# A change to a kernel

A Trainium2 kernel in Tile. Each change is traced through the code before it is run; then its result is given, and at the end why.

## The inputs

From the reference program:

~~~python
D_MODEL = 1024
BATCH = 1
SEQ = 512
DEPTH = 1
D_MIX = D_MODEL
N_MIXERS = 4
GROUP_W = D_MIX // N_MIXERS
HEAD_DIM = 64
N_HEADS_G = GROUP_W // HEAD_DIM
SSD_STATE = 128
SSD_CONV = 4
SSD_CHUNK = 128
RWKV_DECAY_LORA = 32
RWKV_A_LORA = 32
RWKV_GATE_LORA = 64
RWKV_GN_EPS = 64e-5
GLA_DK = GROUP_W // 2
GLA_HEAD_K = GLA_DK // N_HEADS_G
GLA_GATE_LORA = 16
GLA_GATE_TAU = 16.0
GLA_CHUNK = 64
MLSTM_CONV = 4
MLSTM_CHUNK = 64
N_EXPERTS = 32
TOP_K = 4
D_EXPERT = D_MODEL
SWIGLU_LIMIT = 7.0
SWIGLU_ALPHA = 1.702
EXPERT_BLOCK = 128
PLE_DIM = 256
DEEPNORM_ALPHA = (2 * DEPTH) ** 0.25
DEEPNORM_BETA = (8 * DEPTH) ** -0.25
LN_EPS = 1e-5
NORM_EPS = 1e-5
SSD_SPLITS = (GROUP_W, GROUP_W, SSD_STATE, SSD_STATE, N_HEADS_G)
RWKV_SPLITS = (GROUP_W, GROUP_W, GROUP_W, RWKV_DECAY_LORA, RWKV_A_LORA, RWKV_GATE_LORA)
GLA_SPLITS = (GLA_DK, GLA_DK, GROUP_W, GLA_GATE_LORA, GROUP_W)
MLSTM_SPLITS = (GROUP_W, GROUP_W, GROUP_W, N_HEADS_G, N_HEADS_G, GROUP_W)
~~~

The reference program's inputs, by name, type and shape:

~~~text
x: float32 [1, 512, 1024]
p: float32 [1, 1, 512, 256]
w_in: float32 [1, 1024, 3484]
w_out: float32 [1, 1024, 1024]
ln1_g: float32 [1, 1024]
ln1_b: float32 [1, 1024]
ssd_conv_w: float32 [1, 4, 512]
ssd_conv_b: float32 [1, 512]
ssd_a_log: float32 [1, 4]
ssd_dt_bias: float32 [1, 4]
ssd_d: float32 [1, 4]
ssd_norm_g: float32 [1, 256]
rwkv_mu: float32 [1, 896]
rwkv_w0: float32 [1, 256]
rwkv_w_up: float32 [1, 32, 256]
rwkv_a0: float32 [1, 256]
rwkv_a_up: float32 [1, 32, 256]
rwkv_g_up: float32 [1, 64, 256]
rwkv_k_k: float32 [1, 256]
rwkv_k_a: float32 [1, 256]
rwkv_r_k: float32 [1, 4, 64]
rwkv_ln_g: float32 [1, 256]
rwkv_ln_b: float32 [1, 256]
gla_gate_up: float32 [1, 16, 128]
gla_gate_b: float32 [1, 128]
gla_norm_g: float32 [1, 256]
mlstm_conv_w: float32 [1, 4, 512]
mlstm_conv_b: float32 [1, 512]
mlstm_i_b: float32 [1, 4]
mlstm_f_b: float32 [1, 4]
mlstm_norm_g: float32 [1, 256]
router_w: float32 [1, 1024, 32]
router_b: float32 [1, 32]
exp_w_gu: float32 [1, 32, 1024, 2048]
exp_b_gu: float32 [1, 32, 2048]
exp_w_down: float32 [1, 32, 1024, 1024]
exp_b_down: float32 [1, 32, 1024]
ple_gate_w: float32 [1, 1024, 1024]
ple_proj: float32 [1, 256, 1024]
ln2_g: float32 [1, 1024]
ln2_b: float32 [1, 1024]
~~~

## The kernel

This version passes the check below. Parts that the changes do not touch are left out, as marked.

~~~python
import math
from contextlib import ExitStack
import concourse.bass as bass
import concourse.tile as tile
from concourse import mybir
from concourse._compat import with_exitstack
F32 = mybir.dt.float32
F32R = mybir.dt.float32r
BF = mybir.dt.bfloat16
I32 = mybir.dt.int32
U32 = mybir.dt.uint32
AF = mybir.ActivationFunctionType
ALU = mybir.AluOpType
PSUM = bass.MemoryType.PSUM
DRAM = bass.MemoryType.DRAM
ALPHA = 2.0 ** 0.25
T = 512
D = 1024
E = 32
# ... lines 20 to 34 stand in the diff
BI = {n: i for i, n in enumerate(BLOCKS)}
GROUPS = ["sz", "go", "mv", "gv", "mo"]
GI = {n: i for i, n in enumerate(GROUPS)}
PV = {}
def _pv(name, n):
    PV[name] = (sum(w for _, w in PV.values()), n)
for _n, _w in (("mu", 7), ("w0", 2), ("a0", 2), ("kk", 2), ("ka", 2), ("rk", 2), ("lng", 2), ("lnb", 2),
               ("scw", 16), ("scb", 4), ("ggb", 1), ("mcw", 16), ("mcb", 4)):
    _pv(_n, _w)
NPV = sum(w for _, w in PV.values())
@with_exitstack
def tile_hybrid_trunk(ctx: ExitStack, tc: tile.TileContext, A, out, dbg=None):
    nc = tc.nc
    v, s, g, pe, sy = nc.vector, nc.scalar, nc.gpsimd, nc.tensor, nc.sync
    const = ctx.enter_context(tc.tile_pool(name="const", bufs=1))
    dram = ctx.enter_context(tc.tile_pool(name="dram", bufs=1, space=DRAM))
    ident = const.tile([128, 128], F32, name="ident")
    g.memset(ident, 1.0)
    g.affine_select(out=ident, in_=ident, compare_op=ALU.is_equal, fill=0.0, base=0,
# ... lines 54 to 57 left out
    g.affine_select(out=tri, in_=ones, compare_op=ALU.is_ge, fill=0.0, base=0,
# ... lines 59 to 63 left out
    R = {
        "rankm": const.tile([128, NT, E], F32, name="rankm"),
        "aux": const.tile([128, NT, E, 5], BF, name="aux"),
        "cnt": const.tile([128, E], F32, name="cnt"),
        "biasd": dram.tile([96, 3 * D], BF, name="biasd"),
        "sel": const.tile([96, E], BF, name="sel"),
# ... lines 70 to 73 left out
    rbp = ctx.enter_context(tc.tile_pool(name="rbp", bufs=1, side="right"))
# ... lines 75 to 79 left out
def _rsqrt(nc, pool, y, x, scale, eps, name):
    v = nc.vector
    z, a = pool.tile(y.shape, F32, name=name + "z"), pool.tile(y.shape, F32, name=name + "a")
    yi = y.bitcast(I32)
    if y.shape[-1] == 1:
# ... lines 85 to 87 left out
        for _ in range(3):
# ... lines 89 to 94 left out
    for _ in range(3):
# ... lines 96 to 98 left out
def mixers(tc, nc, A, rbp, dram, mix, ctx, ident, ones, tri, x1d, accd, R, dbg):
    v, s, g, pe, sy = nc.vector, nc.scalar, nc.gpsimd, nc.tensor, nc.sync
    mp = mix.enter_context(tc.tile_pool(name="mp", bufs=1))
    wk = mix.enter_context(tc.tile_pool(name="wk", bufs=1))
    wq = mix.enter_context(tc.tile_pool(name="wq", bufs=1))
    early = ExitStack()
# ... lines 105 to 112 stand in the diff
        pe.matmul(o, l, r, start=start, stop=stop, **kw)
    def flat(t):
        return t.rearrange("p a b -> p (a b)")
    W2 = [128, 2, 512]
    def split(src, shape, name, hi="wh", lo="wl", raw="wr"):
        w = tl(raw, shape, name)
        sy.dma_start(w, src)
        wh, wl = tl(hi, shape, name + "h", F32R), tl(lo, shape, name + "l", F32R)
        s.activation(wh, w, AF.Copy)
        v.tensor_sub(wl, w, wh.bitcast(F32))
        return wh, wl
    def wsplit(i):
        return split(A["wA"][i], [128, KT, 128], "w")
    def warm(n):
        p = ps("m", "warm")
        for _ in range(n):
            mm(p, wt[:, 0:128], wt)
    wt = mp.tile([128, 512], BF, name="wt")
    v.memset(wt, 0.0)
    warm(OPT["wm"][0])
    w0 = wsplit(0)
    x2 = [split(A["xT"][:, 2 * h:2 * h + 2], W2, f"x{h}", "xh", "xh", "zb") for h in range(4)]
    xh, xl = [x[0] for x in x2], [x[1] for x in x2]
# ... lines 136 to 178 left out
    def proj(name):
        i = BI[name]
        wh, wl = w0 if i == 0 else wsplit(i)
# ... lines 182 to 190 left out
    def projt(name):
        i = GI[name]
        w = [split(A["wT"][i, h], [128, 4, 256], "w") for h in range(2)]
        for c in range(NT):
            tk = slice(128 * c, 128 * c + 128)
# ... lines 196 to 203 left out
    def finish_tm(name, k, i, y, tag, pt="m"):
# ... lines 205 to 207 left out
        tk = slice(128 * i, 128 * i + 128)
# ... lines 209 to 214 left out
        if dbg is not None and name in dbg:
# ... lines 216 to 219 left out
        s.activation(dst, p, AF.Copy, scale=omu[:, i:i + 1])
        v.scalar_tensor_tensor(dst[:, 1:], p[:, :511], P("mu", i), dst[:, 1:], op0=ALU.mult, op1=ALU.add)
    HP = [(j, p, slice(64 * p, 64 * p + 64)) for j in range(2) for p in range(2)]
    def rwkv():
        lo = tl("rc", [128, 512], "lo")
# ... lines 225 to 228 left out
        sgw, aa, gg = tl("rb", W2, "sgw"), tl("rb", W2, "aa"), tl("rb", W2, "gg")
# ... lines 230 to 246 left out
        v.tensor_scalar(sgw, sgw, 1.0, None, op0=ALU.add)
        cs = tl("zb", W2, "cs")
        v.tensor_tensor_scan(flat(cs), flat(ris), flat(sgw), 0.0, op0=ALU.mult, op1=ALU.add)
        v.tensor_sub(sgw, cs, sgw)
        ep, em, eex = tl("rb", W2, "ep"), tl("rb", W2, "em"), sgw
        s.activation(ep, cs, AF.Exp, scale=-C0 / 2)
        s.activation(em, cs, AF.Exp, scale=C0 / 2)
        s.activation(eex, sgw, AF.Exp, scale=-C0 / 2)
        kkn, rn, kp = tl("zb", W2, "kkn"), tl("zb", W2, "rn"), tl("rb", W2, "kp")
# ... lines 256 to 264 left out
        v.scalar_tensor_tensor(kp, kp, 1.0, rk_, op0=ALU.add, op1=ALU.mult)
# ... lines 266 to 270 left out
        v.scalar_tensor_tensor(aa, aa, 1.0, kkn, op0=ALU.add, op1=ALU.mult)
# ... lines 272 to 279 left out
            v.scalar_tensor_tensor(rr_[:, j], rr_[:, j], P("rk", j), kp[:, j], op0=ALU.mult, op1=ALU.mult)
# ... lines 281 to 298 left out
        rv_ = tl("rb", W2, "rv")
        for j in range(2):
            shift_mix(proj(f"rv{j}"), 4 + j, rv_[:, j])
# ... lines 302 to 307 left out
        Lx = tl("rb", [128, 32, 32], "Lx")
        for q in range(2):
            sy.dma_start(flat(Lx[64 * q:64 * q + 64]), gd.rearrange("d i c h s u -> (d i c h) (s u)"))
        g.memset(flat(Lx)[:, 0:1024:33], 1.0)
        Tx, pr = tl("rc", [128, 16, 32], "Tx"), tl("rc", [128, 16, 32], "prod")
        iu = tl("rc", [128, 16, 32], "iu", I32)
        g.iota(iu, pattern=[[-1, 16], [1, 32]], base=0, channel_multiplier=0)
        for q in range(2):
            v.tensor_scalar(Tx[64 * q:64 * q + 64], iu[64 * q:64 * q + 64], 16 * q, None, op0=ALU.is_equal)
        for k in range(30, -1, -1):
            n = 32 - k
            v.tensor_tensor(pr[:, :, 0:n], Tx[:, :, k:], Lx[:, k:k + 1, k:].to_broadcast([128, 16, n]), op=ALU.mult)
            v.tensor_reduce(Tx[:, :, k], pr[:, :, 0:n], axis=mybir.AxisListType.X, op=ALU.add)
        Tn = tl("rc", [128, 32, 16], "Tn")
        v.tensor_copy(Tn, Tx.rearrange("p t u -> p u t"))
# ... lines 323 to 329 stand in the diff
        for n in range(2):
            g.memset(Tt[n][96:128, :, 0:32], 0.0)
            for d in range(2):
                for q in range(2):
                    o = 32 * d + 16 * q
                    sy.dma_start(Tt[n][64 + 32 * d:96 + 32 * d, :, o:o + 16],
                                 td[1][q, d, 16 * n:16 * n + 16].rearrange("b (u t) -> u b t", t=16))
        for n in range(2):
            p_ = ps("r", "Q").rearrange("p (b t) -> p b t", t=32)
            for b in range(16):
                i, cc, h = 2 * n + b // 8, b // 4 % 2, b % 4
                mm(p_[96:128, b], G[i][64:96, cc, h, 1, 32:64], AQ[64:96, 16 * n + b], tile_position=(64, 96))
            s.activation(AQ[96:128, 16 * n:16 * n + 16], p_[96:128], AF.Copy)
            p_ = ps("r", "Z").rearrange("p (b t) -> p b t", t=32)
            for b in range(16):
                mm(p_[64:96, b], AQ[96:128, 16 * n + b], Tt[n][96:128, b, 32:64], tile_position=(96, 64))
# ... lines 346 to 349 left out
        def turned(c):
            tk = slice(64 * c, 64 * c + 64)
            KT_, VU = tl("rd", [128, 256], "KT"), tl("rd", [128, 4, 64], "VU")
# ... lines 353 to 360 left out
        for c in range(8):
# ... lines 362 to 367 left out
            pw = ps("r", "WO")
# ... lines 369 to 392 left out
            for h in range(4):
                mm(pw[0:64, 64 * h:64 * h + 64], G[i][64:128, cc, h, 0], VU[64:128, h], start=False, stop=(h == 3),
                   skip_group_check=True, tile_position=(64, 0))
            if cc == 0:
                on = tl("rd", [128, 4, 64], "on")
            s.activation(on[64 * cc:64 * cc + 64].rearrange("p a b -> p (a b)"), pw[0:64, 0:256], AF.Copy)
            if cc == 0:
                continue
            mu = mp.tile([128, 3, 4], F32, name=f"rmu{i}")
            sq = tl("rd", [128, 4, 64], "osq")
# ... lines 403 to 408 left out
            rsqrt(mu[:, 2], mu[:, 1], 1.0 / 64, 64e-5, f"rw{i}")
            v.tensor_tensor(on, on, b4(mu[:, 2]), op=ALU.mult)
            t2 = slice(128 * i, 128 * i + 128)
# ... lines 412 to 427 stand in the diff
        p = proj(name)
        t, th = t or tl("zc", [128, 512], "c_" + name), tl("rc" if t else "mc", [128, 512], "th")
        s.activation(t, p, AF.Identity, scale=H(w, 4 * i + 3), bias=H(b, i))
        for d in (1, 2, 3):
            if name in OPT["conv"]:
                q = tl("mc", [128, 512], "tap")
                s.activation(q[:, d:], p[:, :512 - d], AF.Copy, scale=H(w, 4 * i + 3 - d))
# ... lines 435 to 440 left out
    Z = {}
# ... lines 442 to 445 left out
    def group(name, fn, tag="zb"):
        t_ = Z[name] = tl(tag, [128, NT, 256], "z_" + name)
        for i, p in enumerate(projt(name)):
            if fn == "value":
                s.activation(t_[:, i], p, AF.Copy)
# ... lines 451 to 495 left out
    def wide(src, name, tag="mc"):
# ... lines 497 to 512 left out
    def ssd():
# ... lines 514 to 530 left out
        for c in range(NT):
            tk = slice(128 * c, 128 * c + 128)
# ... lines 533 to 570 left out
            if c:
                yo = tl("md", [128, 256], "yo")
# ... lines 573 to 575 left out
            sq, sr = tl("md", [128, 256], "sq"), mp.tile([128, 2], F32, name=f"srs{c}")
# ... lines 577 to 580 left out
    def mlstm():
        mq, mk, vm = Z["mq"], Z["mk"], Z["mv"]
# ... lines 583 to 592 left out
        for i in reversed(range(NT)):
# ... lines 594 to 604 left out
            hs = lambda h: (slice(64 * (h % 2), 64 * (h % 2) + 64), h // 2)
# ... lines 606 to 625 left out
            rd = mp.tile([128, 5, 4], F32, name=f"rd{i}")
# ... lines 627 to 641 left out
            (v if i in OPT["gm"] else g).tensor_mul(y, y, gv[:, 3])
            finish_tm("y_mlstm", 6, i, y, "rb", "o")
    def gla():
# ... lines 645 to 676 left out
        for c in range(NT):
            tk = slice(128 * c, 128 * c + 128)
# ... lines 679 to 681 left out
            at = tl("mc", [128, 4, 128], "at")
# ... lines 683 to 734 left out
    def residual():
# ... lines 736 to 741 left out
        L["rb"] = mp.tile([128, E], F32, name="rb")
# ... lines 743 to 745 left out
        L["rwg"] = tl("md", [128, KT, E], "rwg")
# ... lines 747 to 753 left out
        v.tensor_add(L["rb"], L["rb"], p[:, 0:E])
        s.activation(L["rs"], p[:, E:2 * E], AF.Copy)
        for i in range(NT):
            xt.append(tl("xh", [128, D], f"xt{i}"))
            sy.dma_start(xt[i], A["xt"][:, i])
            s.activation(xt[i], xt[i], AF.Copy, scale=ALPHA)
    def mixed(p, i, kq, w, first, last):
        tk = slice(128 * i, 128 * i + 128)
        for kk in range(2):
            for y, u in ((0, 0), (1, 0), (0, 1)):
                mm(p, Y[kq][y][:, kk, tk], w[u][:, kk], start=(first and kk + y + u == 0), stop=(last and kk + u == 2))
    def added(p, i, h, total=None):
        hs = slice(512 * h, 512 * h + 512)
        if total is None:
            v.tensor_add(xt[i][:, hs], xt[i][:, hs], p)
        else:
# ... lines 770 to 793 stand in the diff
    def outproj():
        for h in range(2):
            banks = {}
            for n, kqs in enumerate(((2, 1), (0,))):
                w = [wout(h, kq) for kq in kqs]
                ahead(OPT["pf"].get((n, h), 0))
                for i in reversed(range(NT)):
                    if n == 0:
                        banks[i] = ps("pr"[i % 2], "mix")
                    for kq, u in zip(kqs, w):
                        mixed(banks[i], i, kq, u, kq == 2, kq == 0 and not (h == 1 and OPT["hold"]))
                    if n == 1 and not (h == 1 and OPT["hold"]):
# ... lines 806 to 827 left out
    def apply1(i):
        for h in range(2):
            y, hs = xt[i][:, 512 * h:512 * h + 512], slice(512 * h, 512 * h + 512)
# ... lines 831 to 847 left out
    def router(i):
        lgt, oh = L["lgt"], R["oh"]
        xT = tl("xh", [128, KT, 128], "xT")
# ... lines 851 to 859 left out
        v.scalar_tensor_tensor(lgt[:, i], lgt[:, i], rs[:, i, 0:1], L["rb"], op0=ALU.mult, op1=ALU.add)
# ... lines 861 to 895 left out
    R["ring2"] = ctx.enter_context(tc.tile_pool(name="ring2", bufs=RING2, side="right"))
# ... lines 897 to 919 left out
def ranked(nc, R, p, mskb, order=lambda m: m):
# ... lines 921 to 930 left out
def moe(ctx, tc, nc, A, ident, rbp, R, x1d, accd, ovt, ove, out, dbg):
    v, s, g, pe, sy = nc.vector, nc.scalar, nc.gpsimd, nc.tensor, nc.sync
    ring2, bias = R["ring2"], R["bias"]
    xp = ctx.enter_context(tc.tile_pool(name="xp", bufs=1))
    xg = [xp.tile([128, D], F32, name=f"xg{i}", tag=f"xg{i}") for i in range(XG)]
    g.memset(xg[0], 0.0)
    ep = ctx.enter_context(tc.tile_pool(name="ep", bufs=1))
    hp = ctx.enter_context(tc.tile_pool(name="hp", bufs=1))
    dp = ctx.enter_context(tc.tile_pool(name="dp", bufs=2))
    R["pools"]["r3"] = ctx.enter_context(tc.tile_pool(name="ring3", bufs=RING3))
    tp = ctx.enter_context(tc.tile_pool(name="tp", bufs=1))
    R["pools"]["pp"] = tp
    ppt = []
    pp = ctx.enter_context(tc.tile_pool(name="pp", bufs=1, space=PSUM))
    def bank(tag, name):
        return pp.tile([128, 512], F32, name=name, tag=tag, bufs={"tr": 2, "gu": 3, "dn": 3}[tag])
# ... lines 947 to 953 left out
    def onehots(e, pool):
        n = GROUPS_OF[e]
        pt = pool.tile([128, NT, 128 * NS], BF, name="pt")
# ... lines 957 to 960 left out
    def picked(e, pt, rhs, n, tokens, quarters):
        p = bank("tr", "tr")
        ns, m = GROUPS_OF[e], None
        if quarters:
            for s_ in range(ns):
                for i in range(NT):
                    m = ordered(pe.matmul(p[:, 8 * s_:8 * s_ + n], pt[:, i, s_:128 * ns:ns], rhs(i), start=(s_ == 0 and i == 0),
                                          stop=(s_ == ns - 1 and i == NT - 1), skip_group_check=True))
        x = None
        if tokens:
            for i in range(NT):
                m = ordered(pe.matmul(p[0:32 * ns, 32:34], pt[:, i, 0:32 * ns], rhs(i)[:, 0:2], start=(not quarters and i == 0),
# ... lines 973 to 984 left out
            v.tensor_add(gate[:, e, 0:ns], t[:, 0:ns], d[:, 0:ns, 4])
        return m, x
    state = {"pin": False}
# ... lines 988 to 996 stand in the diff
    def ordered(m):
        if state["pin"]:
            tc.keep_in_program_order(m)
        return m
# ... lines 1001 to 1003 left out
    eid, eii = ep.tile([128, E], F32, name="eid"), ep.tile([128, E], I32, name="eii")
    sel2, marks = ep.tile([96, E], BF, name="sel2"), ep.tile([128, NT, E], BF, name="marks")
    def listed():
        n = 32 * (NS - 1)
        R["iotas"][NS - 1] = ep.tile([128, 4, n], BF, name="iotas2")
        g.tensor_copy(R["iotas"][NS - 1], R["iota"][:, None, 0:n].to_broadcast([128, 4, n]))
        e32, add = R["e32"], dict(axis=mybir.AxisListType.X, op=ALU.add)
        row = lambda t: t[:, None].to_broadcast([128, E, E])
        col = lambda t: t[:, :, None].to_broadcast([128, E, E])
        R["oh2"] = ep.tile([128, NT, 4, E], BF, name="oh2")
        key, pos, pk = (ep.tile([128, n], F32, name=x) for n, x in ((E, "key"), (E, "pos"), (4 * NT, "pk")))
        v.scalar_tensor_tensor(key, R["cnt"], 32.0, e32, op0=ALU.mult, op1=ALU.subtract)
        for e in range(2):
            v.memset(key[:, e:e + 1], 1e6 - 1e5 * e)
        big = lambda: dp.tile([128, E, E], BF, name="big", bufs=1)
        t = big()
        v.tensor_tensor(t, row(key), col(key), op=ALU.is_gt)
# ... lines 1021 to 1055 left out
    def load(e):
        n = 32 * GROUPS_OF[e]
        return g.indirect_dma_start(out=xg[TURN.index(e) % XG][0:n], out_offset=None, in_=x1d,
                                    in_offset=bass.IndirectOffsetOnAxis(ap=ixt[0:n, e:e + 1], axis=0),
                                    bounds_check=T - 1, oob_is_err=False).ins
    ring, kept, waits, place = [], {}, {}, {}
    def unit(tag_of, src):
        if R["pre"]:
            ring.append(R["pre"].pop(0))
            return True
        tag, n = R["peek"]()
        old = waits.get((tag, n))
        if old is not None and not kept[old]:
            return False
        w = R["raw"]()
        if isinstance(src, tuple):
# ... lines 1072 to 1090 stand in the diff
    def pump():
        while len(ring) < len(srcs) and unit(None, srcs[len(ring)]):
            pass
    for i in range(len(srcs)):
        kept[i] = False
    def used(i):
        kept[i] = True
        pump()
    def turned(sources, name):
        p = bank("tr", "tr")
        out = []
        for n, src in enumerate(sources):
            for j in range(2):
                ordered(pe.transpose(p[:, 256 * n + 128 * j:256 * n + 128 * j + 128], src[:, 128 * j:128 * j + 128], ident))
        for n, nm in enumerate(name):
            t = hp.tile([128, 2, 128], F32, name=nm, tag="h", bufs=2 * NS)
            s.activation(t.rearrange("p a b -> p (a b)"), p[:, 256 * n:256 * n + 256], AF.Copy)
            out.append(t)
        return out
    def tokens(j):
        n = 32 * GROUPS_OF[TURN[j]]
        t = hp.tile([128, KT, 96], F32, name="x", tag="x", bufs=2)
        for h in range(2):
            p = bank("tr", "tr")
            for k in range(4):
                c = 512 * h + 128 * k
                ordered(pe.transpose(p[:, n * k:n * k + n], xg[j % XG][0:n, c:c + 128], ident[0:n, 0:n]))
            s.activation(t[:, 4 * h:4 * h + 4, 0:n], p[:, 0:4 * n].rearrange("p (k n) -> p k n", k=4), AF.Copy)
        return t
    def opened(e, tag, o, w):
        p = bank(tag, tag)
        sel = (R["sel"] if e < 2 else sel2)[:, TURN[e]:TURN[e] + 1].to_broadcast([96, 32])
        for c in range(4):
            with tc.issue_after(mm0) if e == 0 else ExitStack():
                ordered(pe.matmul(p[32 * c:32 * c + 32, 0:w], sel, bias[:, o + w * c:o + w * c + w], start=True, stop=False,
                                  tile_position=(0, 32 * c)))
        return p
# ... lines 1128 to 1148 stand in the diff
        v.tensor_scalar(a, p[:, 0:256], 7.0, None, op0=ALU.min)
        s.activation(c, a, AF.Sigmoid, scale=1.702)
        v.tensor_scalar(b, p[:, 256:512], 7.0, -7.0, op0=ALU.min, op1=ALU.max)
        v.scalar_tensor_tensor(b, b, 1.0, a, op0=ALU.add, op1=ALU.mult)
        v.tensor_mul(b, b, c)
        return b
    def put(e, s_, p):
        y = dp.tile([128, 256], F32, name="y", bufs=4)
        r = TURN[e]
        last = s.activation(y, p[:, 0:256], AF.Copy, scale=gate[:, r, s_:s_ + 1]).ins
        x = g.indirect_dma_start(out=accq, out_offset=bass.IndirectOffsetOnAxis(ap=ixs[:, r, s_:s_ + 1], axis=0),
                                          in_=y, in_offset=None, compute_op=ALU.add, bounds_check=4 * T - 1,
                                          oob_is_err=False).ins
        if s_ == 0:
            added.append([])
        if e:
            for o in added[-1]:
                tc.declare_no_dep(x, o, reason="groups of one expert's slots hold different tokens, so they add to different rows")
            for o in added[-2]:
                behind(x, o)
        added[-1].append(x)
        return last
    def behind(x, o):
# ... lines 1172 to 1189 stand in the diff
        cap, over = (ep.tile([128, E], F32, name=n) for n in ("ocap", "over"))
        v.memset(cap[:, 0:BIG], 32.0 * NS)
        v.memset(cap[:, BIG:E], 32.0 * NS - 32)
        v.tensor_sub(over, R["cnt"], cap)
# ... lines 1194 to 1196 left out
        on = ep.tile([128, 4 * E], F32, name="oon")
        v.memset(on, 1.0)
        v.tensor_tensor_scan(f2(pos), on, f2(fl), 0.0, op0=ALU.mult, op1=ALU.add)
        tot = ep.tile([128, 1], I32, name="otot")
# ... lines 1201 to 1203 left out
        tab = ep.tile([128, E + 2], F32, name="otab")
# ... lines 1205 to 1220 left out
    def overflow(then):
        with tc.tile_pool(name="ov", bufs=1) as ov:
            n = nc.values_load(tot[0:1, 0:1], min_val=0, max_val=24)
            with tc.For_i(0, n, 1) as j:
                e = nc.values_load(row[0:1, bass.ds(j, 1)], engines=[mybir.EngineType.SP], min_val=0, max_val=E - 1)
                tab = ov.tile([128, E + 2], F32, name="tab")
                sy.dma_start(tab, ovt[bass.ds(j, 1)].to_broadcast([128, E + 2]))
                w32 = ov.tile([128, NT, E], F32, name="w32")
                rk = ov.tile([128, NT, 4], F32, name="rk")
                oneh = tab[:, None, 0:E].to_broadcast([128, NT, E])
                v.tensor_tensor(w32, R["rankm"], oneh, op=ALU.mult)
                v.tensor_reduce(rk[:, :, 0], w32, axis=mybir.AxisListType.X, op=ALU.add)
                v.tensor_scalar(rk[:, :, 0], rk[:, :, 0], tab[:, E:E + 1], None, op0=ALU.subtract)
                for q in range(3):
                    v.tensor_tensor(w32, R["aux"][:, :, :, 2 + q], oneh, op=ALU.mult)
                    v.tensor_reduce(rk[:, :, 1 + q], w32, axis=mybir.AxisListType.X, op=ALU.add)
                ax = ov.tile([128, NT, 5], BF, name="ax")
                v.tensor_copy(ax[:, :, 0:2], R["auxi"])
                v.tensor_copy(ax[:, :, 2:5], rk[:, :, 1:4])
                pt = ov.tile([128, NT, 128], BF, name="pt")
                p = bank("tr", "tr")
                for i in range(NT):
                    v.tensor_scalar(pt[:, i], R["iota"], rk[:, i, 0:1], None, op0=ALU.is_equal)
                    pe.matmul(p[:, 0:5], pt[:, i], ax[:, i], start=(i == 0), stop=(i == NT - 1))
                d = ov.tile([128, 8], F32, name="d")
                gi_ = ov.tile([128, 1], I32, name="gi")
                v.tensor_copy(d[:, 0:5], p[:, 0:5])
# ... lines 1248 to 1255 stand in the diff
                                     in_offset=bass.IndirectOffsetOnAxis(ap=gi_, axis=0),
                                     bounds_check=T - 1, oob_is_err=False)
                def turn_(src, n, name):
                    t = big(name).rearrange("p (k t) -> p k t", t=128)
                    for h in range(n // 4):
                        p = bank("tr", "tr")
                        for k in range(4):
                            pe.transpose(p[:, 128 * k:128 * k + 128], src[:, 512 * h + 128 * k:512 * h + 128 * k + 128],
                                         ident)
                        v.tensor_copy(t[:, 4 * h:4 * h + 4].rearrange("p a b -> p (a b)"), p)
                    return t
# ... lines 1267 to 1273 stand in the diff
                    sy.dma_start(bb, A["bias"][bass.ds(e, 1), o:o + D].to_broadcast([128, D]))
                    for i in range(2):
                        t = view(bb, i)
                        v.tensor_add(t, t, ps[i].rearrange("p (c n) -> p c n", n=256))
# ... lines 1278 to 1280 left out
                xT = turn_(x, KT, "xT")
                act = big("act")
                for h in range(2):
                    ps = [bank("gu", f"gu{i}") for i in range(2)]
                    gl = product(ps, xT, range(h, 16, 2), gl_, D * h)
# ... lines 1286 to 1292 left out
                hT = turn_(act, KT, "hT")
                ps = [bank("dn", f"dn{i}") for i in range(2)]
                y = product(ps, hT, range(16, 24), dn_, 2 * D)
                v.tensor_scalar(y, y, d[:, 3:4], None, op0=ALU.mult)
                g.indirect_dma_start(out=accd, out_offset=bass.IndirectOffsetOnAxis(ap=gi_, axis=0),
# ... lines 1298 to 1302 left out
    xT = tokens(0)
# ... lines 1304 to 1308 left out
    for j in range(E):
        r, more = TURN[j], j + 1 < E
        ns = GROUPS_OF[r]
        act, hT, nxt = [], [], None
# ... lines 1313 to 1335 left out
        if j == OPT["em"]:
            embed(2, "dn")
        hT.extend(turned(act[:ns - 1], ["h"] * (ns - 1)))
        if more and j:
            nxt = tokens(j + 1)
        hT.extend(turned(act[ns - 1:], ["h"]))
        pd = []
        for g_ in range(ns):
            pd.append(opened(j, "dn", 2048, 256))
            down(pd[g_], j, hT[g_], range(3), g_ == ns - 1)
        for k in range(3, KT):
            for g_ in range(ns):
                down(pd[g_], j, hT[g_], [k], g_ == ns - 1)
        if j == OPT["em"]:
            embed(3, "gu")
        if more and not j:
            nxt = tokens(j + 1)
        for g_ in range(ns):
            last = put(j, g_, pd[g_])
        xT = nxt
# ... lines 1356 to 1362 stand in the diff
                pe.transpose(p[:, 128 * k:128 * k + 128], src[:, 512 * h + 128 * k:512 * h + 128 * k + 128], ident)
            p = p.rearrange("p (k t) -> p k t", t=128)
            s.activation(hi[:, 4 * h:4 * h + 4], p, AF.Copy, scale=ALPHA)
            v.scalar_tensor_tensor(lo[:, 4 * h:4 * h + 4], p, ALPHA, hi[:, 4 * h:4 * h + 4].bitcast(F32), op0=ALU.mult,
                                   op1=ALU.subtract)
        return hi, lo
    with tc.issue_after(last):
        gateweights()
    p = bank("gu", "warm")
    for _ in range(32):
        tc.keep_in_program_order(pe.matmul(p, R["iota"], R["oh"].rearrange("p i a e -> p (i a e)"), start=True, stop=True))
    tl = ctx.enter_context(tc.tile_pool(name="tl", bufs=1))
    l2 = []
# ... lines 1376 to 1382 stand in the diff
                    for o in added[-1]:
                        behind(hl, o)
            if dbg is not None and "acc" in dbg:
                sy.dma_start(dbg["acc"][128 * i:128 * i + 128], hs[i])
        if not l2:
            l2.extend(xp.tile([128, D], F32, name=n, tag=f"xg{i}") for i, n in enumerate(("l2g", "l2b")))
            for t_, n in zip(l2, ("ln2_g", "ln2_b")):
                with tc.issue_after(hl):
                    sy.dma_start(t_, A[n].to_broadcast([128, D]))
        for i in range(NT):
            hT = transposed(hs[i])
            cuts = [slice(0, 512), slice(512, D)] if i < NT - 1 else [slice(0, 512), slice(512, 768), slice(768, D)]
            st = tl.tile([128, 3, 6], F32, name="st", bufs=2)
            q = None
            for h, n in enumerate(cuts):
                w = n.stop - n.start
                p = bank("gu", "gu")[:, :w]
                with tc.issue_after(q) if i and h else ExitStack():
                    for k in range(KT):
                        (xh, xl), (wh, wl) = [t[:, k] for t in hT], [t[:, n] for t in wg[k]]
                        pe.matmul(p, xh, wh, start=(k == 0), stop=False)
                        pe.matmul(p, xl, wh, start=False, stop=False)
                        q = pe.matmul(p, xh, wl, start=False, stop=(k == KT - 1)).ins
                a = dp.tile([128, 512], F32, name="sg", tag="gs"[h % 2] + "t", bufs=1)[:, :w]
# ... lines 1407 to 1426 left out
def _lay_out(inp, experts=True):
# ... lines 1428 to 1446 left out
    wa = np.stack([small if n == "small" else w[:, cols[n]:cols[n] + 128] for n in BLOCKS])
    r["wA"] = wa.reshape(len(BLOCKS), KT, 128, 128).transpose(0, 2, 1, 3)
    wt = np.stack([w[:, cols[n]:cols[n] + 256] for n in GROUPS])
    r["wT"] = wt.reshape(len(GROUPS), 2, 4, 128, 256).transpose(0, 1, 3, 2, 4)
    r["gv"] = np.concatenate([np.repeat(a["ssd_d"][0], 64), a["ssd_norm_g"][0], a["gla_norm_g"][0],
                              a["mlstm_norm_g"][0]])[None]
    f = lambda z, n: z.reshape(n, 128).T
    pv = [f(a["rwkv_mu"][0], 7), f(a["rwkv_w0"][0], 2), f(a["rwkv_a0"][0], 2), f(a["rwkv_k_k"][0], 2),
          f(a["rwkv_k_a"][0], 2), f(a["rwkv_r_k"][0].reshape(-1), 2), f(a["rwkv_ln_g"][0], 2),
          f(a["rwkv_ln_b"][0], 2),
          a["ssd_conv_w"][0].reshape(4, 4, 128).transpose(2, 1, 0).reshape(128, 16), f(a["ssd_conv_b"][0], 4),
          f(a["gla_gate_b"][0], 1),
          a["mlstm_conv_w"][0].reshape(4, 4, 128).transpose(2, 1, 0).reshape(128, 16), f(a["mlstm_conv_b"][0], 4)]
    r["pv"] = np.concatenate(pv, 1)
    assert r["pv"].shape[1] == NPV
    r["tv"] = np.broadcast_to(np.concatenate([a["ssd_dt_bias"][0], a["ssd_a_log"][0], a["mlstm_f_b"][0],
                                              a["mlstm_i_b"][0]]), (128, 16))
    r["up"] = np.concatenate([a["rwkv_w_up"][0], a["rwkv_a_up"][0], a["rwkv_g_up"][0]], 0)
    r["gup"] = a["gla_gate_up"][0]
    r["wO"] = a["w_out"][0].reshape(4, 2, 128, 2, 512).transpose(3, 0, 2, 1, 4)
    r["rw"] = a["router_w"][0].reshape(KT, 128, E).transpose(1, 0, 2)
    for o, n in (("rb", "router_b"), ("ln1_g", "ln1_g"), ("ln1_b", "ln1_b"), ("ln2_g", "ln2_g"), ("ln2_b", "ln2_b")):
        r[o] = a[n]
# ... lines 1470 to 1481 stand in the diff
    import concourse.bacc as _bacc
    import concourse.tile as _tile
    from concourse import mybir as _mybir
    from concourse.bass_utils import run_bass_kernel_spmd as _run
    nc = _bacc.Bacc("TRN2", target_bir_lowering=False, num_devices=1)
    arrays, A = {}, {}
    for name, a in _lay_out({n: inputs[n] for n in _INS}).items():
        arrays[f"in_{name}_dram"] = a
        A[name] = nc.dram_tensor(f"in_{name}_dram", a.shape, _mybir.dt.from_np(a.dtype), kind="ExternalInput").ap()
    outs = []
    for i, (shape, dtype) in enumerate(_OUTS):
        dt = _mybir.dt.from_np(_np.dtype(dtype))
        outs.append(nc.dram_tensor(f"out_{i}_dram", shape, dt, kind="ExternalOutput").ap())
    with _tile.TileContext(nc, schedule_with_timeline_sim=True) as tc:
        tile_hybrid_trunk(tc, A, *outs)
    r = _run(nc, [arrays], core_ids=[0])
    return r.results[0]["out_0_dram"]
~~~

## The check

Each version is built for the chip and then run in the instruction-level simulator with its race detector on. The run must end, and the outputs must be finite and agree with the reference within bounds. A version can fail by a data race, a semaphore race, a deadlock, NaN or inf, wrong values, a read of memory that it has not written, or a refusal by the build. The simulator fills memory that was never written with NaN and refuses most reads of bytes that still belong to an earlier tile. Tile gives a tile its slot at its first write; tiles of one tag take their slots in the order in which the code first writes them, while other ready work may be reordered; a deadlock over slots is found when the kernel is built. The race detector takes semaphore waits and drains, with what follows from them, as order. Queue order serves between TensorE's matmuls and transposes, except in the row-tile case below; on another engine it does not order a compute instruction's write after an earlier compute instruction's read, whatever the distance. It also counts as data races, when nothing orders them, two engines on one PSUM bank and 32-partition quadrant, reads included; two matmuls from different row tiles of one tiling mode into one bank and quadrant; and two Pool instructions in which different Q7 cores both read or both write the same 16 partitions, the cores being counted from each operand's start partition. A wait on an engine's compute instruction covers its earlier compute instructions. Most reads of SBUF or PSUM bytes last written under another tensor's name are refused, padding included.

## Change 1, to the kernel above

~~~diff
--- before.py
+++ after.py
@@ -20,15 +20,17 @@
 NT = 4
 KT = 8
 C0 = math.exp(-0.5)
-SLOTS = {"rb": 14, "xh": 8, "wr": 2, "wh": 2, "wl": 2, "zb": 4, "zc": 7, "yy": 2, "rc": 4, "rd": 6, "mc": 5, "md": 4}
+SLOTS = {"rb": 7, "xh": 8, "wr": 2, "wh": 2, "wl": 2, "zb": 4, "zc": 7, "yy": 2, "rc": 4, "rd": 6, "mc": 5, "md": 4}
 BANKS = {"r": 2, "o": 1, "p": 2, "m": 3}
-RING2 = 8
-RING3, XG, AB = 8, 2, 2
+RING2 = 4
+RING3, XG, AB = 4, 2, 2
 NS = 3
 BIG = 18
 TURN = [0, 1] + sorted(range(2, 32), key=lambda r: (r - 1.5) / (BIG - 2) if r < BIG else (r - BIG + 0.7) / (32 - BIG))
 GROUPS_OF = [NS if r < BIG else NS - 1 for r in range(32)]
-OPT = {"conv": ("sx0",), "lnt": ("vv","va","aa","va"), "lov": ("zb",), "pl": (0,5,8,13,16,21), "pt": (), "em": 20, "wk": 6, "ml": 0, "hold": 0, "gm": (0,), "pe": 0, "order": "SABZDIgvLqmoM", "wm": (10,8,0), "bn": (), "ad": (), "rb": (2,0,3), "pf": {(0,1):15}, "ex": 4, "xq": 1, "aq": 1,  "ap": 2, "t1": (8,8), "pa": 1,  "op": ((2,1),(0,))}
+MATES = [('sgw', 'aa'), ('gg', 'rr'), ('rk', 'ep'), ('em', 'kp'), ('AR0', 'AR1'), ('KB0', 'KB1'), ('G0', 'G1'), ('G2', 'G3'), ('rv', 'Lx'),
+         ('Tt0', 'Tt1'), ('mq', 'mk')]
+OPT = {"conv": ("sx0",), "lnt": ("vv","va","aa","va"), "lov": ("zb",), "pl": (0,5,8,13,16,21), "pt": (), "em": 20, "wk": 6, "ml": 0, "hold": 0, "gm": (0,), "pe": 0, "order": "SABZDIgvLqmoM", "wm": (10,8,0), "bn": (), "ad": (), "rb": (2,0,3), "pf": {(0,1):7}, "ex": 2, "xq": 1, "aq": 1,  "ap": 2, "t1": (8,8), "pa": 1,  "op": ((2,1),(0,))}
 EMPTY = 4096.0
 BLOCKS = ["lora", "rk0", "rk1", "rr0", "rr1", "rv0", "rv1", "small", "sx0", "sx1", "sB", "sC",
           "mq0", "mq1", "mk0", "mk1", "gq", "gk"]
@@ -105,8 +107,20 @@
     wrp = ctx.enter_context(tc.tile_pool(name="wrp", bufs=1, side="right"))
     wz = early.enter_context(tc.tile_pool(name="wz", bufs=1, side="right"))
     pg = mix.enter_context(tc.tile_pool(name="pg", bufs=1, space=PSUM))
+    open_ = {}
     def tl(tag, shape, name, dtype=F32):
-        return {"rb": rbp, "zb": wz, "zc": wz, "rd": wz, "wr": wrp, "yy": wq, "rc": wq, "mc": wq}.get(tag, wk).tile(shape, dtype, name=name, tag=tag, bufs=SLOTS[tag])
+        if tag == "rb":
+            key = next((m for m in MATES if name in m), dtype)
+            t = open_.pop(key, None)
+            if t is None:
+                t = rbp.tile([128, 2 * D], dtype, name=name, tag=tag, bufs=SLOTS[tag])
+                open_[key] = t
+                t = t[:, 0:D]
+            else:
+                t = t[:, D:2 * D]
+            names = "abcd"[:len(shape) - 1]
+            return t.rearrange(f"p ({' '.join(names)}) -> p {' '.join(names)}", **dict(zip(names, shape[1:])))
+        return {"zb": wz, "zc": wz, "rd": wz, "wr": wrp, "yy": wq, "rc": wq, "mc": wq}.get(tag, wk).tile(shape, dtype, name=name, tag=tag, bufs=SLOTS[tag])
     def ps(tag, name):
         return pg.tile([128, 512], F32, name=name, tag=tag, bufs=BANKS[tag])
     def mm(o, l, r, start=True, stop=True, **kw):
@@ -323,7 +337,7 @@
         td = [dram.tile([2, 2, 32, 512], F32, name=f"td{n}") for n in range(2)]
         for t_, src in zip(td, (Tx, Tn)):
             sy.dma_start(t_.rearrange("q d b n -> (q d b) n"), flat(src))
-        AQ = tl("rb", [128, 32, 32], "AQ")
+        AQ = Lx
         Tt = [tl("rb", [128, 16, 64], f"Tt{n}") for n in range(2)]
         for q in range(2):
             sy.dma_start(AQ[64 + 16 * q:80 + 16 * q], td[0][q, 0].rearrange("b (t u) -> t b u", u=32))
@@ -412,16 +426,21 @@
             p_ = ps("o", "oT")
             for j in range(2):
                 pe.transpose(p_[:, 128 * j:128 * j + 128], flat(on)[:, 128 * j:128 * j + 128], ident)
-            yo = tl("rd", [128, 2, 128], "yo")
+            yo = tl("rd", [128, 2, 128], "yo") if i else flat(AQ)[:, 0:256].rearrange("p (j t) -> p j t", j=2)
             for j in range(2):
                 v.scalar_tensor_tensor(yo[:, j], p_[:, 128 * j:128 * j + 128], P("lng", j), bonus[:, j, t2],
                                        op0=ALU.mult, op1=ALU.add)
             v.tensor_mul(yo, yo, gg[:, :, t2])
             if i == 0:
+                yo0 = yo
+                continue
+            if i == 1:
                 Y[1] = [tl("rb", W2, "y_rwkv" + x, F32R) for x in "hl"]
             Yr = Y[1]
-            s.activation(Yr[0][:, :, t2], yo, AF.Copy)
-            v.tensor_sub(Yr[1][:, :, t2], yo, Yr[0][:, :, t2].bitcast(F32))
+            for y_, k in ((yo0, 0), (yo, 1)) if i == 1 else ((yo, i),):
+                tk = slice(128 * k, 128 * k + 128)
+                s.activation(Yr[0][:, :, tk], y_, AF.Copy)
+                v.tensor_sub(Yr[1][:, :, tk], y_, Yr[0][:, :, tk].bitcast(F32))
             if dbg is not None and "y_rwkv" in dbg:
                 sy.dma_start(dbg["y_rwkv"][:, :, t2], yo)
     def conv(name, w, b, i, t=None):
@@ -770,24 +789,33 @@
             v.scalar_tensor_tensor(xt[i][:, hs], p, 1.0, xt[i][:, hs], op0=ALU.mult, op1=ALU.add, accum_out=total)
     def wout(h, kq, *tags):
         return split(A["wO"][h, kq], [128, 2, 512], "wo", *tags)
-    seq = ["rb"] * 7 + ["r2"] * RING2 + ["rb"] * (SLOTS["rb"] - 9) + ["wr"] * 2 + ["r3"] * RING3 + ["rb"] * 2
-    room = {**SLOTS, "r2": RING2, "r3": RING3, "pp": NT}
+    seq = ["rb"] * 3 + ["r2"] * RING2 + ["rb"] * (SLOTS["rb"] - 4) + ["wr"] + ["r3"] * RING3 + ["rb"]
+    room = {**SLOTS, "r2": RING2, "r3": RING3, "pp": NT // 2, "wr": 1}
     def raw(look=False):
         n = R["n"]
         if n < len(seq) + OPT["ex"]:
-            tag = (seq[:-2] + ["pp"] * OPT["ex"] + seq[-2:])[n]
+            tag = (seq[:-1] + ["pp"] * OPT["ex"] + seq[-1:])[n]
         else:
             tag = seq[(n - OPT["ex"]) % len(seq)]
         if look:
             return tag, R["at"].get(tag, 0) % room[tag]
         R["n"] += 1
         R["at"][tag] = R["at"].get(tag, 0) + 1
-        return R["pools"][tag].tile([128, D], F32, name="w", tag=tag, bufs=room[tag])
+        if tag == "wr":
+            return [wrp.tile([128, D], F32, name="w", tag=tag, bufs=SLOTS[tag]) for _ in range(2)]
+        return R["pools"][tag].tile([128, 2 * D], F32, name="w", tag=tag, bufs=room[tag])
+    def loaded(w, src):
+        if isinstance(w, list):
+            for h in range(2):
+                sy.dma_start(w[h], src[:, D * h:D * h + D])
+        else:
+            sy.dma_start(w[:, 0:src.shape[-1]], src)
+    R["loaded"] = loaded
     def ahead(n):
         for _ in range(n):
             R["taken"].append(raw(look=True))
             w = raw()
-            sy.dma_start(w, A["we"][0, len(R["pre"])])
+            loaded(w, A["we"][0, len(R["pre"])])
             R["pre"].append(w)
     R["pre"], R["raw"], R["n"], R["at"], R["taken"] = [], raw, 0, {}, []
     R["peek"] = lambda: raw(look=True)
@@ -988,9 +1016,12 @@
     wg = []
     def gateweights():
         for k in range(KT):
-            w = ring[len(srcs) - KT + k]
-            pool, tag, n = [(R["pools"]["r3"], "r3", RING3), (R["pools"]["wr"], "wr", SLOTS["wr"])][k] if k < 2 else (rbp, "rb", SLOTS["rb"])
-            hi, lo = (pool.tile([128, D], F32R, name=x, tag=tag, bufs=n) for x in ("wh", "wl"))
+            w = part(len(srcs) - KT // 2 + k // 2, D * (k % 2), D)
+            if k == 0:
+                hi, lo = (R["pools"]["wr"].tile([128, D], F32R, name=x, tag="wr", bufs=SLOTS["wr"]) for x in ("wh", "wl"))
+            else:
+                t = rbp.tile([128, 2 * D], F32R, name="whl", tag="rb", bufs=SLOTS["rb"])
+                hi, lo = t[:, 0:D], t[:, D:2 * D]
             s.activation(hi, w, AF.Copy)
             v.tensor_sub(lo, w, hi.bitcast(F32))
             wg.append((hi, lo))
@@ -1072,19 +1103,21 @@
             j, u = src
             if j not in place:
                 place[j] = nc.values_load(eii[0:1, TURN[j]:TURN[j] + 1], engines=[mybir.EngineType.SP], min_val=0, max_val=E - 1)
-            sy.dma_start(w[:, None], A["we"][bass.ds(place[j], 1), u].rearrange("o p n -> p o n"))
-        else:
-            sy.dma_start(w, src)
+            src = A["we"][bass.ds(place[j], 1), u].rearrange("o p n -> p (o n)")
+        R["loaded"](w, src)
         waits[tag, n] = len(ring)
         ring.append(w)
         return True
     srcs = []
     for e in range(E):
         if e == OPT["em"]:
-            srcs += [A["pT"], A["pproj"][0], A["pproj"][1]]
-        srcs += [A["we"][e, u] if e < 2 else (e, u) for u in range(24)]
-    srcs += [A["pgw"][k] for k in range(KT)]
-    base = lambda e: 24 * e + (3 if e >= OPT["em"] else 0)
+            srcs += [A["pT"], A["pproj"]]
+        srcs += [A["we"][e, u] if e < 2 else (e, u) for u in range(12)]
+    srcs += [A["pgw"][k] for k in range(KT // 2)]
+    base = lambda e: 12 * e + (2 if e >= OPT["em"] else 0)
+    def part(i, at, n):
+        w = ring[i]
+        return w[at // D][:, at % D:at % D + n] if isinstance(w, list) else w[:, at:at + n]
     npre = len(R["pre"])
     for i, (tag, n) in enumerate(R["taken"]):
         waits[tag, n] = i
@@ -1128,21 +1161,20 @@
     def up(p, e, xT, g_, ks, last):
         for k in ks:
             for c in range(4):
-                w = ring[base(e) + 2 * k + c // 2][:, 512 * (c % 2):512 * (c % 2) + 512]
+                w = part(base(e) + k, 512 * c, 512)
                 ordered(pe.matmul(p[32 * c:32 * c + 32], xT[:, k, g_:32 * GROUPS_OF[TURN[e]]:GROUPS_OF[TURN[e]]], w,
                                   start=False, stop=(k == KT - 1), tile_position=(0, 32 * c)))
             if last:
-                used(base(e) + 2 * k)
-                used(base(e) + 2 * k + 1)
+                used(base(e) + k)
     def down(p, e, hT, ks, last):
         m = None
         for k in ks:
             for c in range(4):
-                w = ring[base(e) + 16 + k][:, 256 * c:256 * c + 256]
+                w = part(base(e) + 8 + k // 2, D * (k % 2) + 256 * c, 256)
                 m = ordered(pe.matmul(p[32 * c:32 * c + 32, 0:256], hT[:, k % 2, 32 * (k // 2):32 * (k // 2) + 32], w,
                                       start=False, stop=(k == KT - 1), tile_position=(0, 32 * c)))
-            if last:
-                used(base(e) + 16 + k)
+            if last and k % 2:
+                used(base(e) + 8 + k // 2)
         return m
     def swiglu(p):
         a, b, c = (dp.tile([128, 256], F32, name=n, tag=n, bufs={"a": AB, "b": NS, "c": 1}[n]) for n in "abc")
@@ -1172,18 +1204,18 @@
         tc.add_manual_dep(x, o.name, mybir.DependencyInfo(mybir.DependencyClass.Sync, mybir.DependencyReason.DATA), reason="adds to the same rows")
     added = []
     def embed(i, tag):
-        at = base(OPT["em"]) - 3
-        pT, *pw = ring[at:at + 3]
-        ppt.append(tp.tile([128, D], F32, name=f"pp{i}", tag="pp", bufs=NT))
-        tk = slice(128 * i, 128 * i + 128)
+        at = base(OPT["em"]) - 2
+        if i % 2 == 0:
+            t = tp.tile([128, 2 * D], F32, name=f"pp{i}", tag="pp", bufs=NT // 2)
+            ppt.extend((t[:, 0:D], t[:, D:2 * D]))
         for h in range(2):
             p = bank(tag, "emb")
             n = slice(512 * h, 512 * h + 512)
             for k in range(2):
-                ordered(pe.matmul(p, pT[:, 512 * k:512 * k + 512][:, tk], pw[k][:, n], start=(k == 0), stop=(k == 1)))
+                ordered(pe.matmul(p, part(at, 512 * k + 128 * i, 128), part(at + 1, D * k + 512 * h, 512), start=(k == 0), stop=(k == 1)))
             s.activation(ppt[i][:, n], p, AF.Copy)
         if i == NT - 1:
-            for i in range(3):
+            for i in range(2):
                 used(at + i)
     def blocks():
         fl, pos, M = (ep.tile([128, 4, E], F32, name=n) for n in ("ofl", "opos", "oM"))
@@ -1248,8 +1280,14 @@
                 v.scalar_tensor_tensor(gi_, d[:, 0:1], EMPTY, d[:, 1:2], op0=ALU.add, op1=ALU.add)
                 v.tensor_add(d[:, 3:4], d[:, 2:3], d[:, 3:4])
                 v.tensor_add(d[:, 3:4], d[:, 3:4], d[:, 4:5])
+                half = {}
                 def big(name):
-                    return ring2.tile([128, D], F32, name=name, tag="r2", bufs=RING2)
+                    if name in half:
+                        return half.pop(name)[:, D:2 * D]
+                    t = ring2.tile([128, 2 * D], F32, name=name, tag="r2", bufs=RING2)
+                    if name in ("x", "act"):
+                        half[{"x": "xT", "act": "hT"}[name]] = t
+                    return t[:, 0:D]
                 x = big("x")
                 g.memset(x, 0.0)
                 g.indirect_dma_start(out=x, out_offset=None, in_=x1d,
@@ -1267,7 +1305,7 @@
                 def product(ps, xT, units, view, o):
                     for k in range(KT):
                         wt = big("wt")
-                        sy.dma_start(wt[:, None], A["we"][bass.ds(e, 1), units[k]].rearrange("o p n -> p o n"))
+                        sy.dma_start(wt, A["we"][bass.ds(e, 1), units[k] // 2][:, :, D * (units[k] % 2):][:, :, 0:D].rearrange("o p n -> p (o n)"))
                         for i in range(2):
                             pe.matmul(ps[i], xT[:, k], view(wt, i), start=(k == 0), stop=(k == KT - 1))
                     bb = big("bb")
@@ -1356,7 +1394,8 @@
     state["pin"] = False
     r3 = R["pools"]["r3"]
     def transposed(src):
-        hi, lo = (r3.tile([128, KT, 128], F32R, name="h" + x, tag="r3", bufs=RING3) for x in "hl")
+        t = r3.tile([128, 2, KT, 128], F32R, name="hhl", tag="r3", bufs=RING3)
+        hi, lo = t[:, 0], t[:, 1]
         for h in range(2):
             p = bank("tr", "tr")
             for k in range(4):
@@ -1376,7 +1415,9 @@
     def finish():
         hs = []
         for i in range(NT):
-            hs.append(ring2.tile([128, D], F32, name=f"h{i}", tag="r2", bufs=RING2))
+            if i % 2 == 0:
+                t = ring2.tile([128, 2 * D], F32, name=f"h{i}", tag="r2", bufs=RING2)
+                hs += [t[:, 0:D], t[:, D:2 * D]]
             for n in (slice(0, 512), slice(512, D)):
                 hl = sy.dma_start(hs[i][:, n], accd[128 * i:128 * i + 128, n]).ins
                 if not l2:
@@ -1470,12 +1511,15 @@
     r["lnT"] = np.stack([a[n][0].reshape(KT, 128).T for n in ("ln1_g", "ln1_b")], 1)
     bg = a["exp_b_gu"][0].reshape(E, 2, 4, 256).transpose(0, 2, 1, 3).reshape(E, 2 * D)
     r["bias"] = np.concatenate([bg, a["exp_b_down"][0]], 1)
+    def pairs(z):
+        z = z.reshape(*z.shape[:-3], z.shape[-3] // 2, 2, 128, D)
+        return np.swapaxes(z, -3, -2).reshape(*z.shape[:-3], 128, 2 * D)
     if experts:
         gu = a["exp_w_gu"][0].reshape(E, KT, 128, 2, 2, 2, 256).transpose(0, 1, 4, 2, 5, 3, 6).reshape(E, 16, 128, D)
-        r["we"] = np.concatenate([gu, a["exp_w_down"][0].reshape(E, KT, 128, D)], 1)
+        r["we"] = pairs(np.concatenate([gu, a["exp_w_down"][0].reshape(E, KT, 128, D)], 1))
     r["pT"] = a["p"][0, 0].T.reshape(2, 128, T).transpose(1, 0, 2).reshape(128, 2 * T)
-    r["pproj"] = a["ple_proj"][0].reshape(2, 128, D)
-    r["pgw"] = a["ple_gate_w"][0].reshape(KT, 128, D)
+    r["pproj"] = pairs(a["ple_proj"][0].reshape(2, 128, D))[0]
+    r["pgw"] = pairs(a["ple_gate_w"][0].reshape(KT, 128, D))
     return {k: np.ascontiguousarray(v) for k, v in r.items()}
 def kernel(**inputs):
     import numpy as _np
~~~

### Trace

1. The diff, hunk by hunk.
 - Constants: `rb` goes from 14 slots to 7, `RING2` and `RING3` from 8 to 4, `pf` from 15 to 7, `ex` from 4 to 2; `MATES` is new.
 - `tl`: an `rb` tile is now [128, 2048], handed out as two halves.
 - `AQ = Lx`; rwkv's first `yo` lies in AQ, and `Y[1]` starts at i == 1.
 - `raw`, `loaded`, `ahead`, `unit`, `srcs`, `base` and `part`: double-width ring units.
 - `gateweights`, `up`, `down`, `embed`: indices and tags.
 - Overflow `big` and `product`; `transposed`; `finish`: paired halves.
 - `_lay_out`: `pairs`.

2. Space. 7 × 8 KiB equals 14 × 4 KiB in `rb`. r2 and r3 become 4 × 8 in place of 8 × 4, and pp 2 × 8 in place of 4 × 4. wr keeps two 4 KiB tiles. No pool grows.

3. `tl`. `name in m` is tuple membership, so "rv" matches only ('rv', 'Lx'). For [128, 32, 32] the pattern is "p (a b) -> p a b" over 1024 columns. G's uses `G[i][64:96, cc, h, 1, 32:64]` need four free names, which "abcd" has. A tile of another size than 1024 would fail, but the allocations of AR, KB and G are left out.

4. Do seven slots suffice in rwkv? A pair frees when both halves are done. Early pairs are sgw/aa, gg/rr, rk/ep and em/kp; AR, KB and G0/G1 make seven. G2/G3 needs one early pair free, and sgw/aa, rk/ep and em/kp serve the computation before the solve. At the peak the likely live set is gg/rr, AR, KB, G0/G1, G2/G3, rv/Lx and Tt: seven. A strict rotation would stick on gg, but slots come from a free pool. `Y[1]` would be an eighth tile; its first write now follows i == 1, after the printed `G[i]` matmuls of chunks 0 to 3, so G0/G1 can be free. The count is exact, and some accessors are unseen.

5. `AQ = Lx`: are Lx values overwritten early? The DMA into AQ[64:96] reads `td`, written from Tx, which is computed from Lx. AQ[96:128] is written by an activation whose conflict with the VectorE reads is tracked on one tile. Both 16-row DMAs fill 64 to 95, the activations 96 to 127. All under one name.

6. Does `yo0` clobber live AQ blocks? `flat(AQ)[:, 0:256]` is blocks 0 to 7. From `i, cc, h = 2 * n + b // 8, ...`, block 8i+4cc+h belongs to group i, so blocks 0 to 7 serve i = 0, whose matmuls precede this write and are tracked. Groups 1 to 3 use columns from 256. At i == 1 the loop runs over `((yo0, 0), (yo, 1))`, filling both token ranges; i = 2, 3 write their own. The `continue` skips only the output conversion and a debug store.

7. Ring order. `seq` is rb×3, r2×4, rb×3, wr, r3×4, rb: 16 entries, seven of them rb. The first pass has 18, with pp at 15 and 16; n = 18 gives seq[(18-2)%16] = seq[0]. `ahead(7)` takes three rb and four r2 tiles. Two Y pairs lie in `rb`; with the three loads that is five of seven slots, so the SP queue need not wait for a Y slot that later loads free.

8. Does the short pT (1024 columns) meet a wr list, where `src[:, D * h:D * h + D]` would run out? pT is unit 240: 238 % 16 = 14, an r3 tile. pproj is 241: position 15, rb. Closed. For wr lists, `part` picks `w[at // D]`; spans of 512, 256 and 1024 never cross a half.

9. Layout. `pairs` turns (E,24,128,D) into (E,12,128,2D), halves side by side. Old unit 2k + c//2, column 512*(c%2), is now pair k, column 512c. Old 16+k is pair 8+k//2, half k%2. pproj becomes [128, 2048], pgw (4,128,2048). In the overflow `units[k] // 2` and `units[k] % 2` agree.

10. `rearrange("o p n -> p (o n)")` merges a size-1 `o` with a contiguous run. Numerically it is [128, 2048] or [128, 1024], matching the targets. Whether the builder balks at merging a size-1 dim of unequal stride is not shown.

11. Releases. `down` calls `used` on odd k: `range(3)` releases pair 0 at k = 1, once the other groups have used it; [3], [5], [7] release the rest. pT and pproj are held until embed(3) in j = 20; unit 256 waits for slot r3 of 240, while expert 20 needs only 242 to 253. Expert 21's 254 and 255 fit, and 256 follows after `used`. Dynamic loads start at unit 24, beyond the 18 first entries.

12. `gateweights`. pgw units are 386 to 389: seq 0, 1, 2 (rb) and 3 (r2). rb then has four free slots. k = 1 takes one and 386 frees; k = 2, 3 take two and 387 frees; k = 4, 5 take two and 388 frees; k = 6, 7 take the last two. Seven end in rb, never more. k = 0 uses both wr slots, whose last ring unit is 380.

13. Overflow with four r2 slots: x/xT, act/hT, one wt and one bb is four. `half` is per iteration and each name pops once. Temporaries in the omitted lines could add tiles, which stays open. Unit 389 sits in r2 until k = 7, but the printed `gateweights()` stands ahead of `finish`; the overflow call is left out.

14. `finish` takes two r2 pairs, `transposed` one r3 pair per call; slices keep [128, KT, 128]. `embed` allocates pp at i = 0 and 2, and the two pp ring units belong to experts 1 or earlier.

15. Weighing: no printed line gives a wrong index, an unwritten read or an unordered pair. The riskiest access is the `yo0` write into AQ, closed because the AQ matmuls precede this write and are tracked. The remaining risks are a slot deadlock in `rb` or in the overflow's r2, then a refusal of the size-1 merge. The forecast is a pass.

Verdict before the run: it passes the check (chance of passing: 75 in 100).

### Result

The version passed the check. It also gave the right result on a Trainium2 chip.

## Why change 1 passed

A near version deadlocked:

~~~text
DeadlockException: Deadlock detected!
Tile AQ_663 (needed by I-667, InstMemset from kernel.py::340) is waiting for a slot of tag 'rb' of pool 'rbp' (bufs=7); all of that tag's slots are held by AR0_429, G0_444, G2_445, KB0_430, gg_252, rr_337, rv_511.
Tile y_glah_2320 (needed by I-2325, InstActivation from kernel.py::222) is waiting for a slot of tag 'xh' of pool 'wk' (bufs=8); all of that tag's slots are held by x0h_128, x0l_129, x1h_134, x1l_135, x2h_140, x2l_141, x3h_146, x3l_147.
Tile pj_2524 (needed by I-2525, InstMatmult from kernel.py::122) is waiting for a slot of tag 'p' of pool 'pg' (bufs=2); all of that tag's slots are held by pj_2447, pj_2485.
[cut]
~~~

From that version to this one:

~~~diff
--- before.py
+++ after.py
@@ -29,4 +29,6 @@
 TURN = [0, 1] + sorted(range(2, 32), key=lambda r: (r - 1.5) / (BIG - 2) if r < BIG else (r - BIG + 0.7) / (32 - BIG))
 GROUPS_OF = [NS if r < BIG else NS - 1 for r in range(32)]
+MATES = [('sgw', 'aa'), ('gg', 'rr'), ('rk', 'ep'), ('em', 'kp'), ('AR0', 'AR1'), ('KB0', 'KB1'), ('G0', 'G1'), ('G2', 'G3'), ('rv', 'Lx'),
+         ('Tt0', 'Tt1'), ('mq', 'mk')]
 OPT = {"conv": ("sx0",), "lnt": ("vv","va","aa","va"), "lov": ("zb",), "pl": (0,5,8,13,16,21), "pt": (), "em": 20, "wk": 6, "ml": 0, "hold": 0, "gm": (0,), "pe": 0, "order": "SABZDIgvLqmoM", "wm": (10,8,0), "bn": (), "ad": (), "rb": (2,0,3), "pf": {(0,1):7}, "ex": 2, "xq": 1, "aq": 1,  "ap": 2, "t1": (8,8), "pa": 1,  "op": ((2,1),(0,))}
 EMPTY = 4096.0
@@ -109,9 +111,12 @@
     def tl(tag, shape, name, dtype=F32):
         if tag == "rb":
-            t, second = open_.pop(dtype, None), True
+            key = next((m for m in MATES if name in m), dtype)
+            t = open_.pop(key, None)
             if t is None:
-                t, second = rbp.tile([128, 2 * D], dtype, name=name, tag=tag, bufs=SLOTS[tag]), False
-                open_[dtype] = t
-            t = t[:, D:2 * D] if second else t[:, 0:D]
+                t = rbp.tile([128, 2 * D], dtype, name=name, tag=tag, bufs=SLOTS[tag])
+                open_[key] = t
+                t = t[:, 0:D]
+            else:
+                t = t[:, D:2 * D]
             names = "abcd"[:len(shape) - 1]
             return t.rearrange(f"p ({' '.join(names)}) -> p {' '.join(names)}", **dict(zip(names, shape[1:])))
@@ -333,5 +338,5 @@
         for t_, src in zip(td, (Tx, Tn)):
             sy.dma_start(t_.rearrange("q d b n -> (q d b) n"), flat(src))
-        AQ = tl("rb", [128, 32, 32], "AQ")
+        AQ = Lx
         Tt = [tl("rb", [128, 16, 64], f"Tt{n}") for n in range(2)]
         for q in range(2):
@@ -422,5 +427,5 @@
             for j in range(2):
                 pe.transpose(p_[:, 128 * j:128 * j + 128], flat(on)[:, 128 * j:128 * j + 128], ident)
-            yo = tl("rd", [128, 2, 128], "yo")
+            yo = tl("rd", [128, 2, 128], "yo") if i else flat(AQ)[:, 0:256].rearrange("p (j t) -> p j t", j=2)
             for j in range(2):
                 v.scalar_tensor_tensor(yo[:, j], p_[:, 128 * j:128 * j + 128], P("lng", j), bonus[:, j, t2],
@@ -428,8 +433,13 @@
             v.tensor_mul(yo, yo, gg[:, :, t2])
             if i == 0:
+                yo0 = yo
+                continue
+            if i == 1:
                 Y[1] = [tl("rb", W2, "y_rwkv" + x, F32R) for x in "hl"]
             Yr = Y[1]
-            s.activation(Yr[0][:, :, t2], yo, AF.Copy)
-            v.tensor_sub(Yr[1][:, :, t2], yo, Yr[0][:, :, t2].bitcast(F32))
+            for y_, k in ((yo0, 0), (yo, 1)) if i == 1 else ((yo, i),):
+                tk = slice(128 * k, 128 * k + 128)
+                s.activation(Yr[0][:, :, tk], y_, AF.Copy)
+                v.tensor_sub(Yr[1][:, :, tk], y_, Yr[0][:, :, tk].bitcast(F32))
             if dbg is not None and "y_rwkv" in dbg:
                 sy.dma_start(dbg["y_rwkv"][:, :, t2], yo)
~~~

The tightest place is the `rb` tag: seven double-width slots, each freed only when both halves are done. The near version shows it. There `AQ` was a new `rb` tile and pairing went by dtype alone; its message has `AQ_663` waiting while AR0, G0, G2, KB0, gg, rr and rv hold all seven. gg and rr sat in two different tiles, each keeping a whole slot.

Three edits close this. `MATES` holds `('gg', 'rr')`, so both share one slot. `AQ = Lx` asks for no tile. That leaves gg/rr, AR, KB, G0/G1, G2/G3, rv/Lx and Tt0/Tt1: seven.

`Y[1]`, an F32R pair that cannot share an F32 tile, would be an eighth. It is now allocated under `if i == 1:`, when the printed reads of G0 and G1 are past, so that pair can free its slot. The i == 0 result waits in `flat(AQ)[:, 0:256]`, blocks 0 to 7, which by `i, cc, h = 2 * n + b // 8, b // 4 % 2, b % 4` belong to i = 0 alone.

The rule comes from the message and Tile's slot rule: a tile needs a free slot at its first write. That the `Y[1]` delay was needed by itself is likely; not run.

The trace in hindsight. The forecast was right. Steps 4 and 5 decided it: the seven-tile live set and `AQ = Lx`.

Step 14 holds in "the two pp ring units belong to experts 1 or earlier", though it could be tighter: pp stands at n = 15 and 16, and expert 1 has units 12 to 23, so both are expert 1's.

The other recounted numbers hold: 16 `seq` entries, 18 first entries, pT at 240, pgw at 386 to 389, and unit 380 as the last in wr.

Steps 3, 4 and 13 rested on left-out lines (the AR, KB and G shapes, other accessors, overflow temporaries), and step 10 on the builder. The pass settles the build doubts, the size-1 merge included. Whether the overflow loop ran is not shown.

To carry over. When single tiles are merged into paired halves of fewer slots, list the pairs live at the tightest point: a pair keeps its slot until its longer-lived half is done, so check that mates die together and that each late allocation comes after a pair has freed.
